# A change to a kernel

A Trainium2 kernel in raw Bass. Each change is traced through the code before it is run; then its result is given, and at the end why.

## The inputs

From the reference program:

~~~python
D_MODEL = 1024
BATCH = 1
SEQ = 256
DEPTH = 2
DEC_BATCH = 8
DEC_SEQ = 8
PAST_LEN = 2048
PAGE_SIZE = 128
N_AB_LAYERS = (DEPTH + 1) // 2
N_C_LAYERS = DEPTH // 2
CONV_W = 4
CHUNK = 64
EPS = 1e-6
GDN_HEADS = D_MODEL // 256
GDN_DK = 128
GDN_DV = 128
GDN_QK = GDN_HEADS * GDN_DK
GDN_V = GDN_HEADS * GDN_DV
GDN_CONV_DIM = 2 * GDN_QK + GDN_V
HG_HEADS = D_MODEL // 256
HG_DK = 128
HG_DV = 128
HG_K = HG_HEADS * HG_DK
HG_V = HG_HEADS * HG_DV
AB_SPLIT = (GDN_CONV_DIM, GDN_V, GDN_HEADS, GDN_HEADS, HG_K, HG_K, HG_V, HG_V)
AB_IN = GDN_CONV_DIM + GDN_V + 2 * GDN_HEADS + 2 * HG_K + 2 * HG_V
AB_OUT = GDN_V + HG_V
SSD_DINNER = 2 * D_MODEL
SSD_HEADDIM = 64
SSD_HEADS = SSD_DINNER // SSD_HEADDIM
SSD_GROUPS = 4
SSD_HPG = SSD_HEADS // SSD_GROUPS
SSD_STATE = 128
SSD_BC = SSD_GROUPS * SSD_STATE
SSD_CONV_DIM = SSD_DINNER + 2 * SSD_BC
SSD_IN = SSD_DINNER + SSD_CONV_DIM + SSD_HEADS
N_EXPERTS = 16
N_EXPERT_GROUPS = 4
TOP_K = 2
D_EXPERT = D_MODEL // 2
~~~

The reference program's inputs, by name, type and shape:

~~~text
x_prompt: float32 [1, 256, 1024]
x_sample: float32 [8, 8, 1024]
c_prompt: float32 [1, 1024]
c_sample: float32 [8, 1024]
state_gdn: float32 [1, 8, 4, 128, 128]
state_gdn_conv: float32 [1, 8, 3, 1536]
state_hgrn: float32 [1, 8, 4, 128, 128]
state_ssd: float32 [1, 8, 32, 64, 128]
state_ssd_conv: float32 [1, 8, 3, 3072]
w_ada: float32 [2, 1024, 6144]
b_ada: float32 [2, 6144]
norm_mix: float32 [2, 1024]
norm_ffn: float32 [2, 1024]
norm_final: float32 [1024]
ab_w_in: float32 [1, 1024, 4104]
ab_conv_w: float32 [1, 4, 1536]
gdn_a_log: float32 [1, 4]
gdn_dt_bias: float32 [1, 4]
gdn_norm: float32 [1, 128]
hgrn_lb_logits: float32 [3, 512]
hgrn_norm: float32 [1, 128]
ab_w_out: float32 [1, 1024, 1024]
ssd_w_in: float32 [1, 1024, 5152]
ssd_conv_w: float32 [1, 4, 3072]
ssd_conv_b: float32 [1, 3072]
ssd_dt_bias: float32 [1, 32]
ssd_a_log: float32 [1, 32]
ssd_d: float32 [1, 32]
ssd_norm: float32 [1, 2048]
ssd_w_out: float32 [1, 2048, 1024]
router_w: float32 [1024, 16]
router_b: float32 [16]
moe_w_gate: float32 [2, 16, 1024, 512]
moe_w_up: float32 [2, 16, 1024, 512]
moe_w_down: float32 [2, 16, 512, 1024]
~~~

## The kernel

This version passes the check below. Parts that the changes do not touch are left out, as marked.

~~~python
from contextlib import ExitStack, contextmanager
import numpy as np
import concourse.bass as bass
from concourse import mybir
ALU = mybir.AluOpType
ACT = mybir.ActivationFunctionType
AX = mybir.AxisListType
F32 = mybir.dt.float32
U32 = mybir.dt.uint32
P = 128
D = 1024
DK = D // P
PROMPT = 256
SEQS, SEQ_LEN = 8, 8
T = PROMPT + SEQS * SEQ_LEN
# ... lines 16 to 18 left out
MODS = 1 + SEQS
TAPS = 4
PAD = TAPS - 1
UPW = PAD + PROMPT + SEQS * (PAD + SEQ_LEN)
CVW = UPW - PAD
EPS = 1e-6
HEADS = 4
TILE_BLOCKS = 2 * HEADS
BLOCKS = TILE_BLOCKS + HEADS // 2
AB_CONV = 12
# ... lines 29 to 40 left out
SLOT = 2048
SLOTS = 8
BANKS = 4
# ... lines 44 to 50 stand in the diff
COND_ROUTE = ([(0, 10), (0, 11)], [(1, 10), (1, 11)])
COND_RANK = ([(1, 0), (1, 1)], [])
PASSES = 8
TILES = 3
# ... lines 55 to 60 left out
N_NORM = N_MOE0 + 2 * 2
N_SSD = N_NORM + 2 * 10 + 2 * 2
N_OUT1 = N_SSD + 8 + 2 * 2
N_LOADS = N_OUT1 + 6 * E
SSD_PAIRS = (0, 1) + (2, 3, 0, 1, 2, 3) + (2, 3, 2, 3) + (2, 0) + (3, 1, 2, 0)
N_GATES = N_NORM + 2 * 6
N_OUTPUT_BANK = 90
def _slots():
    order = list(range(8)) + [10, 11, 0, 1, 2, 3]
    order += [4 + i % 4 for i in range(N_AB + 4 - len(order))]
    order += [i % RING_SLOTS for i in range(len(order), N_MOE0)]
    for q in SSD_PAIRS:
        order += [2 * q, 2 * q + 1]
# ... lines 74 to 77 left out
SMALL = {}
# ... lines 79 to 88 left out
CONST = {}
# ... lines 90 to 95 left out
MOE_CONST = {}
# ... lines 97 to 102 left out
SSD_CONST = {}
# ... lines 104 to 112 left out
    def at(self, sem, more=0):
        v = self.n.get(id(sem), 0) + more
        if id(sem) in self.turn:
            i, per = self.turn[id(sem)]
            v = i * per + v
        return v
    def up(self, sem, k=1):
        self.n[id(sem)] = self.n.get(id(sem), 0) + k
        return self.at(sem)
# ... lines 122 to 130 left out
def spread(ap, axis, n):
    ap = ap.unsqueeze(axis)
    shape = list(ap.shape)
    shape[axis] = n
    return ap.to_broadcast(shape)
def trunk_program(nc, a, out):
    with ExitStack() as ctx:
        def sb(name, cols, parts=P):
            return ctx.enter_context(nc.sbuf_tensor(name, [parts, cols], F32))
        def sem(name):
            return ctx.enter_context(nc.semaphore(name))
# ... lines 142 to 152 left out
        rs = sb("rs", T)
# ... lines 154 to 164 left out
        def W(name):
            at, n = SMALL[name]
            return small[:, at:at + n]
# ... lines 168 to 171 left out
        ident2, seq, own = K("ident2"), K("seq"), K("own")
# ... lines 173 to 175 left out
        psum = [ctx.enter_context(nc.psum_tensor(f"bank{i}", [P, BANK], F32)) for i in range(2 * BANKS)]
        def area(at, cols, parts=P):
# ... lines 178 to 191 left out
        UP0 = lo(AB_CONV * UPW)
        CV0 = lo(4 * 348)
# ... lines 194 to 196 left out
        CO0 = lo(AB_CONV * T)
# ... lines 198 to 203 left out
        QKE = top(N)
        HSA = QKE[:, 0:T]
        assert top.free[0][0] - N + T <= RING_LOW + 2 * SLOT
        ATT, KM, ED0, SSH, SS = top(N), top(SEQS * 2 * P), top(B), top(SEQS * HEADS * P), top(SEQS * HEADS * P)
        U, CT, PROD = (KM[:, i * N:(i + 1) * N] for i in range(3))
# ... lines 209 to 212 left out
        first = Plan((0, ab_free))
# ... lines 214 to 216 left out
        BV, M, MT = LATE[:, 0:BLOCKS * P], LATE[:, BLOCKS * P:BLOCKS * P + N], LATE[:, BLOCKS * P + N:]
# ... lines 218 to 321 left out
        tails_in = sem("tails_in")
# ... lines 323 to 348 left out
        weights_used = sem("weights_used")
        act_full, act_free = sem("act_full"), sem("act_free")
        dve_full, dve_free = sem("dve_full"), sem("dve_free")
# ... lines 352 to 355 left out
        pe_from_dve = sem("pe_from_dve")
        pe_from_act = sem("pe_from_act")
        conv_in_ready = sem("conv_in_ready")
# ... lines 359 to 389 left out
        normed = sem("normed")
        h_scaled = sem("h_scaled")
        h_shifted = sem("h_shifted")
# ... lines 393 to 408 left out
        def _(sp):
            n = Count()
            def load(src):
                i = n.n.get(id(weights_used), 0)
                if LAST_IN_SLOT[i] is not None:
                    sp.wait_ge(weights_used, LAST_IN_SLOT[i] + 1)
                n.up(weights_used)
                sp.dma_start(slot(SLOT_OF[i]), src).then_inc(weights_in[SLOT_OF[i]], 16)
            def load_cond(groups):
                for layer, g_ in groups:
                    load_blocks(a["w_ada"], range(2 * (12 * layer + g_), 2 * (12 * layer + g_) + 2))
            def load_blocks(w, blocks):
                for i in blocks:
                    load(w[i])
# ... lines 423 to 449 left out
            sp.dma_start(x[:, :], a["x_t"]).then_inc(x_in, 16)
            sp.dma_start(cs[:, :], a["c_t"]).then_inc(cond_in, 16)
# ... lines 452 to 460 stand in the diff
            sp.wait_ge(mixer_done, 1)
            sp.wait_ge(stored, 80)
            sp.dma_start(MOE, a["moe_consts"]).then_inc(moe_consts_in, 16)
            load_cond(COND_NORM[0] + COND_ROUTE[0] + COND_RANK[0])
            experts(0)
            sp.wait_ge(weights_used, N_MOE0 - 8)
            sp.dma_start(SSDC, a["ssd_consts"]).then_inc(ssd_consts_in, 16)
            load_cond(COND_NORM[1])
# ... lines 469 to 472 left out
            sp.wait_ge(weights_used, N_NORM + 6)
            state_in(0)
            ssd_in(6)
            sp.wait_ge(weights_used, N_GATES)
# ... lines 477 to 501 left out
        def _(pool_eng):
# ... lines 503 to 507 left out
            pool_eng.dma_start(convst[:, 0:AB_CONV * SEQS * PAD], a["gdn_conv_t"]).then_inc(conv_state_in, 16)
            store(out["gdn_conv"], convnew[:, 0:AB_CONV * MODS * PAD])
            pool_eng.dma_start(convst[:, :], a["ssd_conv_t"]).then_inc(conv_state_in, 16)
            pool_eng.wait_ge(conv_silu, AB_CONV)
            pool_eng.dma_start(levels, a["levels"]).then_inc(levels_in, 16)
            pool_eng.wait_ge(weights_used, 14)
# ... lines 514 to 540 left out
        def _(pe):
            n = Count()
            def bank_for_act():
                i = n.n.get(id(act_full), 0)
                if i >= BANKS:
                    pe.wait_ge(act_free, n.at(act_full, 1 - BANKS))
                n.up(act_full)
                return psum[i % BANKS]
            def bank_for_dve():
                i = n.n.get(id(dve_full), 0)
                if i >= BANKS:
                    pe.wait_ge(dve_free, n.at(dve_full, 1 - BANKS))
                n.up(dve_full)
                return psum[BANKS + i % BANKS]
            def slot_read(full):
                pe.wait_ge(full, n.at(full))
                pe.sem_inc(weights_used, 1)
            def next_slot():
                i = n.n.get(id(weights_used), 0)
                q = SLOT_OF[i]
                n.up(weights_used)
                n.up(weights_in[q], 16)
                pe.wait_ge(weights_in[q], n.at(weights_in[q]))
                return slot(q)
            def from_dve():
                pe.wait_ge(pe_from_dve, n.up(pe_from_dve))
            def from_act():
                pe.wait_ge(pe_from_act, n.up(pe_from_act))
            def projections(rhs, nk, groups, bank, full, between={}, after={}, amid={}):
                for _g in range(groups):
                    ws = [next_slot().rearrange("p (k n) -> p k n", n=BANK) for _ in range(nk // 4)]
                    for mt in range(4):
                        b = bank()
                        for kk in range(nk):
                            mm = pe.matmul(b[:, 0:T], ws[kk // 4][:, kk % 4, mt * P:(mt + 1) * P],
                                           rhs[:, kk * T:(kk + 1) * T], start=(kk == 0), stop=(kk == nk - 1))
                            if mt == 3 and kk % 4 == 3 and kk < nk - 1:
                                mm.then_inc(weights_used, 1)
                            if kk == 3:
                                for stage in amid.get(4 * _g + mt, []):
                                    stage()
                        mm.then_inc(full, 1)
                        if mt == 3:
                            slot_read(full)
# ... lines 585 to 601 stand in the diff
                from_act()
                b = bank_for_dve()
                for mt in range(4):
                    mm = pe.transpose(b[:, mt * P:(mt + 1) * P], cond[:, at * BANK + mt * P:at * BANK + (mt + 1) * P], ident)
                mm.then_inc(dve_full, 1)
            def conditioning(groups):
                for i in range(len(groups)):
                    cond_product()
                    if i:
                        cond_turn()
                if groups:
                    cond_turn()
# ... lines 614 to 619 left out
            def h_ready(kk):
                if kk % 2 == 0:
                    pe.wait_ge(h_scaled, n.up(h_scaled))
                else:
                    pe.wait_ge(h_shifted, n.up(h_shifted))
# ... lines 625 to 635 left out
            def blocks(first, last, width, b, lhs, rhs):
# ... lines 637 to 644 left out
            def turned(bank, full, src):
                for c in range(TILES):
# ... lines 647 to 655 left out
                    mm.then_inc(full, 1)
# ... lines 657 to 670 left out
            def sample_updates(j, kendm, v):
                hp, q4 = divmod(j, 2)
# ... lines 673 to 702 left out
                    i = tile * HEADS + hh
                    mm = pe.matmul(b[:, hh * P:(hh + 1) * P], col(kend, i, P, half(o)), col(v, i, P, half(o)), start=True, stop=True)
                mm.then_inc(dve_full, 1)
# ... lines 706 to 715 stand in the diff
                def token_scalars():
                    from_act()
                    b = bank_for_dve()
                    for c in range(2):
                        pe.matmul(b[:, c * AB_TAIL:(c + 1) * AB_TAIL], HSA[:, c * P:(c + 1) * P], K("tail_sum"), start=True, stop=True)
                    of_half = K("tail_sum").rearrange("p (k q o) -> p o k q", k=2, o=2)
                    for o in range(2):
                        mm = pe.matmul(b[half(o), 2 * AB_TAIL:2 * AB_TAIL + 4].rearrange("p (k q) -> p k q", k=2), HSA[:, PROMPT:T], of_half[:, o], start=True, stop=True)
                    mm.then_inc(dve_full, 1)
                def decay_sums():
# ... lines 726 to 733 left out
                def decay_matrices():
# ... lines 735 to 744 left out
                    b = bank_for_act()
# ... lines 746 to 749 left out
                        mm = pe.matmul(b[half(o), w:2 * w], ones[half(o), 0:C], RB[half(o), TB:N], start=False, stop=True)
                    mm.then_inc(act_full, 1)
                def decays_by_feature():
# ... lines 753 to 759 stand in the diff
                def k_norms():
                    from_dve()
                    head_norms(NR, range(HEADS, 2 * HEADS))
                def q_norms():
                    head_norms(NR, range(HEADS))
                def gram():
                    from_dve()
                    both = CO0[:, 0:2 * B].rearrange("p (two n) -> p two n", two=2)
# ... lines 768 to 780 left out
                def over(bank, full, half_, lhs, rhs):
                    for first, last in runs(half_):
                        blocks(first, last, C, bank(), lhs, rhs).then_inc(full, 1)
# ... lines 784 to 792 left out
                def outer(lv):
                    def stage():
                        mt = (MT, CT)[lv % 2]
# ... lines 796 to 800 left out
                def solved():
                    from_dve()
                    mt = lambda i, o: col(MT if i < TILE_BLOCKS else CT, i, C, half(o))
# ... lines 804 to 809 left out
                    for first, last in ((0, HEADS), (HEADS, TILE_BLOCKS), (TILE_BLOCKS, BLOCKS)):
                        blocks(first, last, P, bank_for_act(), mt, rows(BV)).then_inc(act_full, 1)
                def hgrn_diagonal():
                    pe.wait_ge(hgrn_in, 2)
                    pe.wait_ge(gates_ready, 1)
                    for first, last in runs(1):
                        blocks(first, last, C, bank_for_dve(), lambda i, o: tok(hk, i, o), lambda i, o: tok(hq, i, o)).then_inc(dve_full, 1)
# ... lines 817 to 1055 left out
            def experts(layer):
                tiles = [(c * P, min(P, T - c * P)) for c in range(TILES)]
# ... lines 1058 to 1140 left out
                def down(p_):
# ... lines 1142 to 1144 left out
                    product(banks, lhs, p_, [next_slot(), next_slot()], 0, True, False).then_inc(weights_used, 2)
                    product(banks, lhs, p_, [next_slot(), next_slot()], 2, False, True).then_inc(act_full, 2)
                def down_read():
                    pe.wait_ge(act_full, n.at(act_full))
                    pe.sem_inc(weights_used, 2)
# ... lines 1150 to 1192 left out
            def overflow_pass(layer):
                pe.wait_ge(act_free, n.at(act_full))
                pe.wait_ge(dve_free, n.at(dve_full))
                pe.sem_inc(left_weights_free[layer], 1)
# ... lines 1197 to 1205 left out
                with pe.Fori(0, E) as e:
# ... lines 1207 to 1217 left out
                    for dt_ in range(DK):
                        for f in range(FT):
                            mm = pe.matmul(psum[dt_][:, 0:T], dw[f // 2][:, f % 2, dt_ * P:(dt_ + 1) * P], ACTV[:, f * T:(f + 1) * T],
# ... lines 1221 to 1223 left out
                    pe.sem_inc(left_weights_free[layer], 1)
                pe.wait_ge(left_banks_free[layer], E + 2)
            pe.wait_ge(consts_in, 32)
            norm_sum()
# ... lines 1228 to 1242 stand in the diff
                if layer == 0:
                    conditioning(COND_NORM[0])
                from_dve()
                experts(layer)
        @block.scalar
        def _(act):
            n = Count()
            def bank():
                i = n.n.get(id(act_full), 0)
                n.up(act_full)
                act.wait_ge(act_full, n.at(act_full))
                return psum[i % BANKS]
            def from_dve():
                act.wait_ge(to_act, n.up(to_act))
            def step(ins):
                ins.then_inc(act_step, 1)
                act.wait_ge(act_step, n.up(act_step))
            def tell(what):
                act.sem_inc(what, 1)
            def banks_read():
                act.wait_ge(act_free, n.at(act_full))
            def squares(dst, src):
                from_dve()
                act.activation(dst, src, ACT.Square).then_inc(pe_from_act, 1)
            def table_of(func):
                act.activation(table[:, :], eps, func)
            def squares_of_x(after):
                for kk in range(DK):
# ... lines 1271 to 1279 stand in the diff
            def conditioning(groups):
                for _ in groups:
                    b = bank()
                    i = n.n.get(id(cond_turned), 0)
                    n.up(cond_turned)
                    if i >= 2:
                        act.wait_ge(cond_turned, i - 1)
                    act.activation(cond[:, (i % 2) * BANK:(i % 2 + 1) * BANK], b[:, :], ACT.Copy).then_inc(act_free, 1)
                    banks_read()
                    tell(pe_from_act)
            def root(scale, dst=rs[:, :]):
                b = bank()
# ... lines 1292 to 1298 stand in the diff
                    while done < upto:
                        act.wait_ge(conv_ready, n.up(conv_ready))
                        cv = CV[:, (done % 4) * 348:(done % 4) * 348 + 347]
                        bb = {} if bias is None else {"bias": bias[:, done:done + 1]}
                        act.activation(CO[:, done * T:done * T + PROMPT], cv[:, 0:PROMPT], ACT.Silu, **bb)
                        act.activation(CO[:, done * T + PROMPT:(done + 1) * T].rearrange("p (b l) -> p b l", l=SEQ_LEN),
# ... lines 1305 to 1311 stand in the diff
                    act.activation(up[:, PAD + PROMPT:].rearrange("p (b l) -> p b l", l=PAD + SEQ_LEN)[:, :, PAD:],
# ... lines 1313 to 1331 stand in the diff
                    act.activation(a_exp0, W("gdn_a_log"), ACT.Exp)
                    step(act.activation(SP, SP, ACT.Exp))
                    act.activation(LN, SP, ACT.Ln, bias=one_col).then_inc(to_dve, 1)
                def decay_matrices():
                    b = bank()
                    act.activation(EDM[:, 0:TB], b[:, 0:TB], ACT.Exp).then_inc(act_free, 1)
                    b = bank()
                    act.activation(EB[:, 0:TB], b[:, 0:TB], ACT.Exp).then_inc(act_free, 1)
                    b = bank()
                    act.activation(EXPS.rearrange("p (two n) -> p two n", two=2)[:, :, TB:N], b[:, 0:2 * w].rearrange("p (two n) -> p two n", two=2), ACT.Exp) \
                        .then_inc(act_free, 1)
                def decays_by_feature():
                    from_dve()
                    act.activation(SCE, SCE, ACT.Exp)
                    for at, n_ in ((0, TB), (TB, w)):
                        for o in range(2):
                            b = bank()
# ... lines 1349 to 1355 stand in the diff
                    act.activation(hf[:, i * T:(i + 1) * T], b[:, 0:T], ACT.Sigmoid)
                    act.activation(hk[:, i * T:(i + 1) * T], b[:, 0:T], ACT.Sigmoid, scale=-1.0).then_inc(act_free, 1)
                def kept(dst, scale=1.0):
                    def evict(i):
                        b = bank()
                        act.activation(dst[:, i * T:(i + 1) * T], b[:, 0:T], ACT.Copy, scale=scale).then_inc(act_free, 1)
                    return evict
                def heard():
                    banks_read()
                    tell(hgrn_in)
                def qk_norms():
                    for i in range(2):
                        b = bank()
                        act.activation(NR[:, i * T:(i + 1) * T], b[:, 0:T], ACT.Sqrt, bias=eps).then_inc(act_free, 1)
# ... lines 1370 to 1374 left out
                def inner(lv):
                    def stage():
                        for first, last in runs(1 << lv):
                            b = bank()
                            act.activation(PROD[:, first * C:last * C], b[:, 0:(last - first) * C], ACT.Copy).then_inc(act_free, 1)
# ... lines 1380 to 1394 left out
                def turned(dst):
                    def stage():
                        for first, last in ((0, HEADS), (HEADS, TILE_BLOCKS), (TILE_BLOCKS, BLOCKS)):
                            b = bank()
                            act.activation(dst[:, first * P:last * P], b[:, 0:(last - first) * P], ACT.Copy).then_inc(act_free, 1)
# ... lines 1400 to 1402 left out
                def solved():
                    for at, n_ in ((0, TB), (TB, w)):
                        for o in range(2):
                            b = bank()
                            act.activation(WT[:, o * N + at:o * N + at + n_], b[:, 0:n_], ACT.Copy).then_inc(act_free, 1)
                    for first, last in ((0, HEADS), (HEADS, TILE_BLOCKS), (TILE_BLOCKS, BLOCKS)):
                        b = bank()
                        act.activation(UTOK[:, first * P:last * P], b[:, 0:(last - first) * P], ACT.Copy).then_inc(act_free, 1)
# ... lines 1411 to 1423 left out
                def outputs(dst, c):
                    b = bank()
                    act.activation(dst.rearrange("p (h t) -> p h t", h=HEADS)[:, :, c * C:(c + 1) * C], b[:, 0:HEADS * C].rearrange("p (h n) -> p h n", h=HEADS), ACT.Copy) \
                        .then_inc(act_free, 1)
                def sample_outputs(dst):
                    for o in range(2):
                        b = bank()
                        act.activation(dst.rearrange("p (q o t) -> p o q t", o=2, t=T)[:, o, :, PROMPT:T], b[:, 0:2 * C].rearrange("p (q n) -> p q n", q=2), ACT.Copy) \
                            .then_inc(act_free, 1)
                    banks_read()
                def head_roots(dst):
                    b = bank()
                    act.activation(dst, b[:, 0:T], ACT.Sqrt, scale=1.0 / P, bias=eps).then_inc(act_free, 1)
# ... lines 1437 to 1443 left out
                act.activation(OSQ, OI, ACT.Square).then_inc(pe_from_act, 1)
                b = bank()
                act.activation(OISH, b[:, 0:2 * P], ACT.Copy).then_inc(act_free, 1)
# ... lines 1447 to 1456 left out
            def ssd():
# ... lines 1458 to 1477 left out
                def decays_of_heads(half_):
                    hs = slice(4 * half_, 4 * half_ + 4)
                    for dst in (e0, e1_):
                        b = bank()
                        act.activation(dst[:, hs, :], b[:, :].rearrange("p (h n) -> p h n", h=4), ACT.Exp).then_inc(act_free, 1)
                    b = bank()
                    act.activation(es[:, hs, :], b[0:C, 0:4 * C].rearrange("p (h n) -> p h n", h=4), ACT.Exp).then_inc(act_free, 1)
# ... lines 1485 to 1490 left out
                for gi in range(SG):
# ... lines 1492 to 1501 left out
                    act.activation(S0, b[:, :], ACT.Copy).then_inc(act_free, 1)
# ... lines 1503 to 1511 left out
            def experts(layer):
                b = bank()
                act.activation(HT, b[:, 0:T], ACT.Copy).then_inc(act_free, 1)
# ... lines 1515 to 1517 left out
                act.activation(SCORES, b[:, 0:TILES * E], ACT.Sigmoid).then_inc(act_free, 1)
                banks_read()
                tell(to_dve)
                for c in range(TILES):
                    for i in range(2):
                        b = bank()
                        r = slice(0, P) if c < TILES - 1 else half(i)
                        act.activation(HTOK[r, c * D + i * BANK:c * D + (i + 1) * BANK], b[r, :], ACT.Copy).then_inc(act_free, 1)
# ... lines 1526 to 1528 left out
                def gathered(p_):
                    for i in range(2):
                        b = bank()
                        act.activation(XT[p_ % 2][:, i * BANK:(i + 1) * BANK], b[:, :], ACT.Copy).then_inc(act_free, 1)
                    banks_read()
                    tell(xt_ready)
                def rows_out(p_):
                    for i in range(2):
                        b = bank()
                        act.activation(YE[p_ % 2][:, i * BANK:(i + 1) * BANK], b[:, :], ACT.Copy).then_inc(act_free, 1)
# ... lines 1539 to 1541 left out
                for p_ in range(PASSES):
# ... lines 1543 to 1546 left out
                    act.activation(SILE, b[:, :], ACT.Silu).then_inc(act_free, 1)
                    banks_read()
                    tell(gate_silu)
                    if p_ == 0:
                        for i in range(4):
                            b = bank()
                            act.activation(BC[:, i * T:(i + 1) * T], b[:, 0:T], ACT.Copy).then_inc(act_free, 1)
# ... lines 1554 to 1571 left out
            squares_of_x(False)
            act.wait_ge(cond_in, 16)
            act.activation(cs[:, :], cs[:, :], ACT.Silu).then_inc(pe_from_act, 1)
# ... lines 1575 to 1582 stand in the diff
                else:
                    ssd()
                squares_of_x(True)
                root(1.0 / D)
                if layer == 0:
                    conditioning(COND_NORM[0])
                scaled(layer, 24)
# ... lines 1590 to 1595 left out
        def _(dve):
            n = Count()
            def bank():
                i = n.n.get(id(dve_full), 0)
                n.up(dve_full)
                dve.wait_ge(dve_full, n.at(dve_full))
                return psum[BANKS + i % BANKS]
            def freed(ins):
                ins.then_inc(dve_free, 1)
                dve.wait_ge(dve_free, n.at(dve_full))
            def step(ins):
                ins.then_inc(dve_step, 1)
                dve.wait_ge(dve_step, n.up(dve_step))
            def tell(what):
                dve.sem_inc(what, 1)
# ... lines 1611 to 1618 left out
            def freed_of_act(ins, i):
                ins.then_inc(act_free, 1)
                dve.wait_ge(act_free, i + 1)
            tt, ts, stt, cp = dve.tensor_tensor, dve.tensor_scalar, dve.scalar_tensor_tensor, dve.tensor_copy
            def v3(ap, k_):
                return ap.rearrange("p (k n) -> p k n", k=k_)
            mods = [m_.rearrange("p (f m) -> p f m", m=MODS) for m_ in (mod0[:, :], MOD1)]
            modv = mods[0]
            def conditioning(groups):
                for layer, g_ in groups:
                    mv = mods[layer]
                    bias = W("b_ada")[:, 48 * layer + 4 * g_:48 * layer + 4 * g_ + 4]
                    b = bank()
                    of_group = mv[:, 4 * g_:4 * g_ + 4, :]
                    strips = b[:, :].rearrange("p (f q m) -> p f m q", q=STRIPS, m=STRIP)[:, :, 0:MODS, :]
# ... lines 1634 to 1643 stand in the diff
            def normalise(first):
                xs, hs = (v3(ap[:, :], DK)[:, :, PROMPT:T] for ap in (x, h))
                h4 = hs.rearrange("p k (b l) -> p k b l", l=SEQ_LEN)
                step(tt(hs, xs, spread(rs[:, PROMPT:T], 1, DK), ALU.mult))
                step(tt(h4, h4, spread(modv[:, first + DK:first + 2 * DK, 1:MODS], 3, SEQ_LEN), ALU.mult))
                tt(h4, h4, spread(modv[:, first:first + DK, 1:MODS], 3, SEQ_LEN), ALU.add).then_inc(pe_from_dve, 1)
                def shifted(kk):
                    hp = h[:, kk * T:kk * T + PROMPT]
                    dve.wait_ge(dve_step, n.up(dve_step))
                    ts(hp, hp, modv[:, first + DK + kk, 0:1], modv[:, first + kk, 0:1], ALU.mult, ALU.add).then_inc(h_shifted, 1)
                for kk in range(DK):
                    ins = tt(h[:, kk * T:kk * T + PROMPT], x[:, kk * T:kk * T + PROMPT], rs[:, 0:PROMPT], ALU.mult)
                    if kk % 2 == 0:
                        ins.then_inc(normed, 1)
                        if kk:
                            shifted(kk - 1)
# ... lines 1660 to 1665 stand in the diff
                    ins = stt(h[:, cols], x[:, cols], W("norm_final")[:, kk:kk + 1], rs[:, :], ALU.mult, ALU.mult)
                    if kk % 2:
                        ins.then_inc(out_ready, 1)
            def residual(src, kk, gate, read):
                m0 = modv[:, gate + kk, 0:1]
                ms = spread(modv[:, gate + kk, 1:MODS], 2, SEQ_LEN)
                xk = x[:, kk * T:(kk + 1) * T]
                stt(xk[:, 0:PROMPT], src[:, 0:PROMPT], m0, xk[:, 0:PROMPT], ALU.mult, ALU.add)
                ins = tt(v3(rs[:, PROMPT:T], SEQS), v3(src[:, PROMPT:T], SEQS), ms, ALU.mult)
                read(ins)
                return tt(xk[:, PROMPT:T], xk[:, PROMPT:T], rs[:, PROMPT:T], ALU.add)
            def conv_states(UP, tiles, layer):
                dve.wait_ge(conv_state_in, 16 * (layer + 1))
                upv = v3(UP, tiles)
# ... lines 1680 to 1690 stand in the diff
                        dve.wait_ge(conv_silu, n.up(conv_silu))
                    step(ts(cv, up[:, 0:CVW], w[:, f * TAPS:f * TAPS + 1], None, ALU.mult))
                    for j in range(1, TAPS):
                        ins = stt(cv, up[:, j:j + CVW], w[:, f * TAPS + j:f * TAPS + j + 1], cv, ALU.mult, ALU.add)
                        if j < TAPS - 1:
                            step(ins)
                        else:
                            ins.then_inc(conv_ready, 1)
                n.up(conv_silu, 4)
                dve.wait_ge(conv_silu, n.at(conv_silu))
                upv = v3(UP, tiles)
                new = convnew[:, 0:tiles * MODS * PAD].rearrange("p (k m l) -> p k m l", k=tiles, m=MODS)
                cp(new[:, :, 0, :], upv[:, :, PROMPT:PROMPT + PAD])
                hist = upv[:, :, PAD + PROMPT:].rearrange("p k (b l) -> p k b l", l=PAD + SEQ_LEN)[:, :, :, SEQ_LEN:]
                done(cp(new[:, :, 1:, :], hist), out_ready)
# ... lines 1706 to 1710 left out
            def ab():
# ... lines 1712 to 1743 left out
                def sums_in():
                    b = bank()
                    tt(SCE[:, 0:BLOCKS], b[:, 0:BLOCKS], GB[:, BLOCKS:2 * BLOCKS], ALU.add)
# ... lines 1747 to 1753 stand in the diff
                from_act()
                done(dve.reciprocal(NR, NR), pe_from_dve)
                for buf, scale in ((KT, 1.0), (QT, float(P) ** -0.5)):
                    for i in range(HEADS):
                        b = bank()
                        v = buf[:, i * T:(i + 1) * T]
                        freed(stt(v, v, scale, b[:, 0:T], ALU.mult, ALU.mult))
                tell(pe_from_dve)
                tiles = ((0, HEADS), (HEADS, TILE_BLOCKS), (TILE_BLOCKS, BLOCKS))
# ... lines 1763 to 1790 left out
                for hh in range(HEADS):
                    cols = slice(hh * T, (hh + 1) * T)
# ... lines 1793 to 1803 left out
                def update(lv):
                    ct, mt = ((CT, MT), (MT, CT))[lv % 2]
# ... lines 1806 to 1839 left out
                for hh in range(HEADS):
                    cols = slice(hh * T, (hh + 1) * T)
# ... lines 1842 to 1908 left out
                def sample_updates(j, states, dec):
                    hp, q4 = divmod(j, 2)
# ... lines 1911 to 1961 left out
            def ssd():
# ... lines 1963 to 1986 left out
                def masked_c(gi):
                    Cf = CO1[:, (SX + SG + gi) * T:(SX + SG + gi + 1) * T]
                    four = lambda ap: ap.rearrange("p (a b n) -> p a b n", a=2, n=STRIP)
# ... lines 1990 to 2001 left out
                for gi in range(SG):
# ... lines 2003 to 2011 left out
                    for c in range(TILES):
                        cols = slice(c * BANK, (c + 1) * BANK)
# ... lines 2014 to 2055 left out
            def route(layer):
# ... lines 2057 to 2094 left out
                four = two.rearrange("p (two e r) -> p two e r", two=2, r=E)
# ... lines 2096 to 2128 left out
            def experts(layer):
                route(layer)
                conditioning(COND_ROUTE[layer] + COND_RANK[layer])
                def outputs(half_):
                    for kk in range(4 * half_, 4 * half_ + 4):
# ... lines 2134 to 2136 left out
                        tt(v3(TMP[:, kk * C:(kk + 1) * C], SEQS), v3(b[:, PROMPT:T], SEQS), spread(modv[:, 40 + kk, 1:MODS], 2, SEQ_LEN),
                           ALU.mult).then_inc(dve_free, 1)
                    dve.wait_ge(dve_free, n.at(dve_full))
# ... lines 2140 to 2173 left out
            def overflow_pass(layer):
                m = Count()
                own = left_step[layer]
                def step(ins):
                    ins.then_inc(own, 1)
                    dve.wait_ge(own, m.up(own))
                dve.wait_ge(ye_ready, PASSES * (layer + 1))
                dve.sem_inc(left_ready[layer], 1)
                step(dve.memset(YACC, 0.0))
                for e in range(E):
                    dve.wait_ge(left_full[layer], e + 1)
                    step(cp(COMB[:, e * T:(e + 1) * T], psum[e % (2 * BANKS)][:, 0:T]))
                    if e % (2 * BANKS) == 2 * BANKS - 1:
                        dve.sem_inc(left_banks_free[layer], 1)
                with dve.Fori(0, E) as e:
                    with m.repeat(e, E, {own: 2 * FT + DK}):
# ... lines 2190 to 2194 left out
                        dve.sem_inc(left_hidden[layer], 1)
                        dve.wait_ge(left_outputs[layer], e + 1)
                        for dt_ in range(DK):
                            y = YACC[:, dt_ * T:(dt_ + 1) * T]
                            step(tt(y, psum[dt_][:, 0:T], y, ALU.add))
                        dve.sem_inc(left_banks_free[layer], 1)
                for kk in range(DK):
                    step(residual(YACC[:, kk * T:(kk + 1) * T], kk, 40, step))
            dve.wait_ge(consts_in, 32)
            for layer in range(2):
# ... lines 2205 to 2213 stand in the diff
                else:
                    ssd()
                for kk in range(DK):
                    if layer == 0 and kk < 4:
                        i = N_OUTPUT_BANK + kk
                        residual(bank_of_act(i), kk, 16, lambda ins: freed_of_act(ins, i)).then_inc(x_ready, 1)
                    else:
                        residual(bank(), kk, 16, freed).then_inc(x_ready, 1)
# ... lines 2222 to 2245 left out
def _constants():
    def put(a, name, v):
        at, cols = CONST[name]
# ... lines 2249 to 2260 left out
    put(a, "own", np.tile((np.arange(STRIP)[None, :] // SEQ_LEN == np.arange(4)[:, None]).reshape(1, -1).astype(np.float32), (P, 1)))
    tok = np.arange(T)
    first = np.where(tok < PROMPT, tok % C == 0, (tok - PROMPT) % SEQ_LEN == 0)
# ... lines 2264 to 2270 left out
def _moe_consts(router):
    a = np.zeros((P, MOE_COLS), np.float32)
    def put(name, v):
        at, cols = MOE_CONST[name]
# ... lines 2275 to 2295 left out
def _ssd_consts():
    a = np.zeros((P, SSD_COLS_IN), np.float32)
    def put(name, v):
        at, cols = SSD_CONST[name]
# ... lines 2300 to 2309 left out
    put("own", np.tile((np.arange(STRIP)[None, :] // SEQ_LEN == np.arange(4)[:, None]).reshape(1, -1), (P, 1)))
    row_seq = i % C // SEQ_LEN
    first = 4 * (i % C // STRIP) + 2 * (i // C)
# ... lines 2313 to 2319 left out
def _small(v):
    a = np.zeros((P, SMALL_COLS), np.float32)
    def put(name, x):
        at, cols = SMALL[name]
# ... lines 2324 to 2332 left out
    put("ab_conv_w", taps(v["ab_conv_w"]))
# ... lines 2334 to 2380 left out
~~~

## The check

Each version is built for the chip and then run in the instruction-level simulator with its race detector on. The run must end, and the outputs must be finite and agree with the reference within bounds. A version can fail by a data race, a semaphore race, a deadlock, NaN or inf, wrong values, a read of memory that it has not written, or a refusal by the build. The simulator fills memory that was never written with NaN and refuses most reads of bytes that still belong to an earlier tile.

## Change 1, to the kernel above

~~~diff
--- before.py
+++ after.py
@@ -44,7 +44,7 @@
 BANK = 512
 STRIP = 32
 STRIPS = P // STRIP
-COND_FIRST = [[(0, g) for g in range(4)]]
+COND_FIRST = ([(0, 0), (0, 2)], [(0, 1), (0, 3)])
 COND_LATE = [(0, g) for g in range(4, 10)] + [(1, 2), (1, 3)]
 COND_NORM = ([(1, 4), (1, 5)], [(1, 6), (1, 7)])
 COND_LAST = [(1, 8), (1, 9)]
@@ -452,9 +452,12 @@
             for dst, src in ((const, a["consts"]), (small, a["small"])):
                 sp.dma_start(dst[:, :], src).then_inc(consts_in, 16)
             load_cond(COND_FIRST[0])
+            load_blocks(a["ab_w_in"], [0])
+            load_cond(COND_FIRST[1])
+            load_blocks(a["ab_w_in"], [1])
             for dst, src in ((ab_tail, a["ab_tail"]), (dt_tail, a["dt_tail"])):
                 sp.dma_start(dst[:, :], src).then_inc(tails_in, 16)
-            for g_ in range(8):
+            for g_ in range(1, 8):
                 load_blocks(a["ab_w_in"], range(2 * g_, 2 * g_ + 2))
             load_cond(COND_LATE)
             load_blocks(a["ab_w_out"], range(4))
@@ -585,17 +588,18 @@
                         for stage in after.get(4 * _g + mt, []):
                             stage()
                     conditioning(between.get(_g, []))
-            def cond_product():
+            def cond_product(release=True):
                 b = bank_for_act()
                 for k0 in (0, 4):
                     w = next_slot().rearrange("p (k n) -> p k n", n=BANK)
                     for kk in range(4):
                         mm = pe.matmul(b[kk * STRIP:(kk + 1) * STRIP, :], cs[:, (k0 + kk) * STRIP:(k0 + kk + 1) * STRIP], w[:, kk, :],
                                        start=(k0 == 0), stop=(k0 == 4))
-                    if k0 == 0:
+                    if k0 == 0 and release:
                         mm.then_inc(weights_used, 1)
                 mm.then_inc(act_full, 1)
-                slot_read(act_full)
+                if release:
+                    slot_read(act_full)
             def cond_turn():
                 at = n.n.get(id(cond_turned), 0) % 2
                 n.up(cond_turned)
@@ -706,10 +710,38 @@
             def ab():
                 QT, KT, VT = CO0[:, 0:B], CO0[:, B:2 * B], CO0[:, 2 * B:3 * B]
                 TB = TILE_BLOCKS * C
+                conditioning(COND_FIRST[0])
+                pe.wait_ge(act_free, 3)
+                pe.wait_ge(dve_free, 2)
+                tiles = [psum[1], psum[BANKS], psum[BANKS + 1], psum[2]]
+                first_w = next_slot().rearrange("p (k n) -> p k n", n=BANK)
+                def half_of_tile(mt, w, k0):
+                    for kk in range(k0, k0 + 4):
+                        if mt == 0:
+                            h_ready(kk)
+                        mm = pe.matmul(tiles[mt][:, 0:T], w[:, kk - k0, mt * P:(mt + 1) * P], h[:, kk * T:(kk + 1) * T], start=(kk == 0), stop=(kk == DK - 1))
+                    return mm
+                from_dve()
+                half_of_tile(0, first_w, 0)
+                half_of_tile(1, first_w, 0)
+                cond_product(False)
+                half_of_tile(2, first_w, 0)
+                half_of_tile(3, first_w, 0).then_inc(weights_used, 1)
+                pe.wait_ge(act_full, n.at(act_full))
+                pe.sem_inc(weights_used, 2)
+                cond_product()
+                cond_turn()
+                cond_turn()
+                from_dve()
+                w = next_slot().rearrange("p (k n) -> p k n", n=BANK)
+                for mt, full in enumerate((act_full, dve_full, dve_full, act_full)):
+                    n.up(full)
+                    half_of_tile(mt, w, 4).then_inc(full, 1)
+                slot_read(act_full)
+                pe.wait_ge(tails_in, 32)
                 b = bank_for_act()
                 for kk in range(DK):
                     q = kk % STRIPS
-                    h_ready(kk)
                     mm = pe.matmul(b[q * STRIP:(q + 1) * STRIP, 0:T], ab_tail[:, kk * STRIP:(kk + 1) * STRIP], h[:, kk * T:(kk + 1) * T],
                                    start=(kk < STRIPS), stop=(kk >= STRIPS))
                 mm.then_inc(act_full, 1)
@@ -753,7 +785,7 @@
                     for at, w in ((0, TB), (TB, N - TB)):
                         for o in range(2):
                             pe.matmul(bank_for_act()[:, 0:w], ones[half(o), :], RG[half(o), at:at + w], start=True, stop=True).then_inc(act_full, 1)
-                projections(h, DK, 3, bank_for_act, act_full, {}, {0: [token_scalars], 3: [decay_sums], 4: [decay_matrices], 5: [decays_by_feature]})
+                projections(h, DK, 2, bank_for_act, act_full, {}, {0: [token_scalars], 3: [decay_sums], 4: [decay_matrices], 5: [decays_by_feature]})
                 def qk_norm_sums():
                     from_act()
                     head_norm_sum(SQ, 2 * HEADS)
@@ -1228,15 +1260,11 @@
             from_act()
             for layer in range(2):
                 if layer == 0:
-                    conditioning(COND_FIRST[0])
-                    pe.wait_ge(tails_in, 32)
-                else:
-                    conditioning(COND_NORM[1])
-                from_dve()
-                if layer == 0:
                     ab()
                     projections(h, DK, 1, bank_for_dve, dve_full)
                 else:
+                    conditioning(COND_NORM[1])
+                    from_dve()
                     ssd()
                     ssd_output()
                 norm_sum()
@@ -1271,9 +1299,9 @@
                     if after:
                         act.wait_ge(x_ready, n.up(x_ready))
                     act.activation(SQUARES[:, kk * T:(kk + 1) * T], x[:, kk * T:(kk + 1) * T], ACT.Square).then_inc(squares_ready, 1)
-            def scaled(layer, first):
+            def scaled(layer, first, blocks=range(0, DK, 2)):
                 mv = (mod0[:, :], MOD1)[layer].rearrange("p (f m) -> p f m", m=MODS)
-                for kk in range(0, DK, 2):
+                for kk in blocks:
                     act.wait_ge(normed, n.up(normed))
                     hp = h[:, kk * T:kk * T + PROMPT]
                     act.activation(hp, hp, ACT.Identity, scale=mv[:, first + DK + kk, 0:1], bias=mv[:, first + kk, 0:1]).then_inc(h_scaled, 1)
@@ -1292,7 +1320,7 @@
                 act.activation(dst, b[:, 0:T], ACT.Sqrt, scale=scale, bias=eps).then_inc(act_free, 1)
                 act.wait_ge(act_free, n.at(act_full))
                 tell(to_dve)
-            def conv_inputs(UP, CV, CO, tiles, bias, own, last=None):
+            def conv_inputs(UP, CV, CO, tiles, bias, own, kept=(), heard=None):
                 done = 0
                 def silus(upto):
                     nonlocal done
@@ -1305,7 +1333,7 @@
                                        cv[:, PAD + PROMPT:].rearrange("p (b l) -> p b l", l=PAD + SEQ_LEN)[:, :, 0:SEQ_LEN],
                                        ACT.Silu, **bb).then_inc(conv_silu, 1)
                         done += 1
-                for f in range(tiles):
+                def evict(f):
                     b = bank()
                     up = UP[:, f * UPW:(f + 1) * UPW]
                     act.activation(up[:, PAD:PAD + PROMPT], b[:, 0:PROMPT], ACT.Copy)
@@ -1313,19 +1341,24 @@
                                    b[:, PROMPT:T].rearrange("p (b l) -> p b l", l=SEQ_LEN), ACT.Copy).then_inc(act_free, 1)
                     banks_read()
                     tell(conv_in_ready)
+                for f in kept:
+                    evict(f)
+                if heard is not None:
+                    heard()
+                for f in range(4 if kept else 0, tiles):
+                    evict(f)
                     silus(f - 1)
                     if f in own:
                         own[f]()
-                if last is not None:
-                    last()
                 silus(tiles)
             def ab():
-                b = bank()
-                act.activation(HSA, b[:, 0:T], ACT.Copy).then_inc(act_free, 1)
-                banks_read()
-                tell(pe_from_act)
                 TB = TILE_BLOCKS * C
                 w = N - TB
+                def tail():
+                    b = bank()
+                    act.activation(HSA, b[:, 0:T], ACT.Copy).then_inc(act_free, 1)
+                    banks_read()
+                    tell(pe_from_act)
                 def softplus():
                     from_dve()
                     act.activation(LB[:, 0:12], LB[:, 0:12], ACT.Exp)
@@ -1349,7 +1382,7 @@
                             act.activation(EGR[:, o * N + at:o * N + at + n_], b[:, 0:n_], ACT.Exp).then_inc(act_free, 1)
                     banks_read()
                     tell(to_dve)
-                conv_inputs(UP0, CV0, CO0, AB_CONV, None, {1: softplus, 4: decay_matrices, 5: decays_by_feature})
+                conv_inputs(UP0, CV0, CO0, AB_CONV, None, {5: softplus, 8: decay_matrices, 9: decays_by_feature}, (0, 3), tail)
                 act.activation(SQ, CO0[:, 0:2 * B], ACT.Square).then_inc(pe_from_act, 1)
                 def gates(i):
                     b = bank()
@@ -1575,8 +1608,13 @@
             act.wait_ge(consts_in, 32)
             for layer in range(2):
                 root(1.0 / D)
-                conditioning(COND_NORM[1] if layer else COND_FIRST[0])
-                scaled(layer, 0)
+                if layer:
+                    conditioning(COND_NORM[1])
+                    scaled(layer, 0)
+                else:
+                    for i in range(2):
+                        conditioning(COND_FIRST[i])
+                        scaled(layer, 0, range(4 * i, 4 * i + 4, 2))
                 if layer == 0:
                     ab()
                     n.up(act_full, 4)
@@ -1634,10 +1672,10 @@
                     freed(dve.tensor_reduce(of_group, strips, AX.X, ALU.add))
                     tell(cond_turned)
                     step(tt(of_group, of_group, spread(bias, 2, MODS), ALU.add))
-                    if g_ in (3, 9):
-                        first, name = (8, "norm_mix") if g_ == 3 else (32, "norm_ffn")
-                        gain = W(name)[:, DK * layer:DK * (layer + 1)]
-                        step(stt(mv[:, first:first + DK, :], mv[:, first:first + DK, :], 1.0, spread(gain, 2, MODS), ALU.add, ALU.mult))
+                    if g_ in (2, 3, 8, 9):
+                        at = DK * layer + 4 * (g_ % 2)
+                        gain = W("norm_mix" if g_ < 4 else "norm_ffn")[:, at:at + 4]
+                        step(stt(of_group, of_group, 1.0, spread(gain, 2, MODS), ALU.add, ALU.mult))
             def root_in():
                 from_act()
                 step(dve.reciprocal(rs[:, :], rs[:, :]))
@@ -1660,6 +1698,21 @@
                     else:
                         ins.then_inc(dve_step, 1)
                 shifted(DK - 1)
+            def normalise_by_halves():
+                hs = v3(h[:, :], DK)[:, :, PROMPT:T].rearrange("p k (b l) -> p k b l", l=SEQ_LEN)
+                for kk in range(DK):
+                    cols = slice(kk * T, (kk + 1) * T)
+                    last = tt(h[:, cols], x[:, cols], rs[:, :], ALU.mult)
+                step(last)
+                for i in range(2):
+                    conditioning(COND_FIRST[i])
+                    dve.sem_inc(normed, 2)
+                    four = hs[:, 4 * i:4 * i + 4]
+                    step(tt(four, four, spread(modv[:, DK + 4 * i:DK + 4 * i + 4, 1:MODS], 3, SEQ_LEN), ALU.mult))
+                    tt(four, four, spread(modv[:, 4 * i:4 * i + 4, 1:MODS], 3, SEQ_LEN), ALU.add).then_inc(pe_from_dve, 1)
+                    for kk in range(4 * i + 1, 4 * i + 4, 2):
+                        hp = h[:, kk * T:kk * T + PROMPT]
+                        ts(hp, hp, modv[:, DK + kk, 0:1], modv[:, kk, 0:1], ALU.mult, ALU.add).then_inc(h_shifted, 1)
             def final_norm():
                 for kk in range(DK):
                     cols = slice(kk * T, (kk + 1) * T)
@@ -1680,11 +1733,17 @@
                 dve.memset(upv[:, :, 0:PAD], 0.0)
                 hist = upv[:, :, PAD + PROMPT:].rearrange("p k (b l) -> p k b l", l=PAD + SEQ_LEN)[:, :, :, 0:PAD]
                 step(cp(hist, convst[:, 0:tiles * SEQS * PAD].rearrange("p (k b l) -> p k b l", k=tiles, b=SEQS)))
-            def convolution(UP, CV, tiles, w, own):
+            def convolution(UP, CV, tiles, w, own, kept=()):
+                for f in kept:
+                    b = bank()
+                    up = UP[:, f * UPW:(f + 1) * UPW]
+                    cp(up[:, PAD:PAD + PROMPT], b[:, 0:PROMPT])
+                    freed(cp(up[:, PAD + PROMPT:].rearrange("p (b l) -> p b l", l=PAD + SEQ_LEN)[:, :, PAD:], v3(b[:, PROMPT:T], SEQS)))
                 for f in range(tiles):
                     if f in own:
                         own[f]()
-                    dve.wait_ge(conv_in_ready, n.up(conv_in_ready))
+                    if f not in kept:
+                        dve.wait_ge(conv_in_ready, n.up(conv_in_ready))
                     up = UP[:, f * UPW:(f + 1) * UPW]
                     cv = CV[:, (f % 4) * 348:(f % 4) * 348 + CVW]
                     if f >= 4:
@@ -1747,7 +1806,7 @@
                     cp(SCE[:, 2 * BLOCKS:3 * BLOCKS], GB[:, BLOCKS:2 * BLOCKS])
                     freed(cp(SCE[:, BLOCKS:2 * BLOCKS], b[:, BLOCKS:2 * BLOCKS]))
                     tell(to_act)
-                convolution(UP0, CV0, AB_CONV, W("ab_conv_w"), {1: scalars_in, 3: scalars_out, 5: sums_in})
+                convolution(UP0, CV0, AB_CONV, W("ab_conv_w"), {4: scalars_in, 6: scalars_out, 8: sums_in}, (1, 2))
                 from_act()
                 tt(sq(EDM)[:, 0:TILE_BLOCKS], sq(EDM)[:, 0:TILE_BLOCKS], spread(incl_p, 1, TILE_BLOCKS), ALU.mult)
                 step(tt(sq(EDM)[:, TILE_BLOCKS:], sq(EDM)[:, TILE_BLOCKS:], spread(incl_s, 1, BLOCKS - TILE_BLOCKS), ALU.mult))
@@ -2205,9 +2264,9 @@
                 modv = mods[layer]
                 root_in()
                 if layer == 0:
-                    conditioning(COND_FIRST[0])
-                normalise(0)
-                if layer:
+                    normalise_by_halves()
+                else:
+                    normalise(0)
                     conditioning(COND_NORM[1])
                 if layer == 0:
                     ab()
~~~

### Trace

1. The diff in order:
- COND_FIRST becomes two rounds, groups (0,2) then (1,3).
- SP load order: round one, `ab_w_in` block 0, round two, block 1, tails, then `range(1, 8)`.
- `cond_product(release=True)` can skip its `weights_used` increments.
- PE `ab()` gains the conditioning and a split first projection over psum[1], [4], [5], [2]; `projections` drops from 3 groups to 2; the PE layer loop drops the matching block.
- ACT: `scaled(blocks)`, `conv_inputs(kept, heard)`, `tail`, `own` keys shifted by 4, layer loop in rounds.
- DVE: gain applied per group, `normalise_by_halves`, `convolution(kept)`, keys shifted by 3, layer loop.

2. Load numbers. Round one is loads 0 to 3, block 0 is load 4, round two is loads 5 to 8, block 1 is load 9. `_slots` gives loads 0 to 7 slots 0 to 7, loads 8 and 9 slots 10 and 11, loads 10 to 13 slots 0 to 3, and load 14 slot 4 (`4 + i % 4`, i = 0). PE calls `next_slot` as 0–3, `first_w` 4, `cond_product(False)` 5 and 6, `cond_product()` 7 and 8, `w` 9. The sequence agrees.

3. Do the hand-picked banks match the counters? `norm_sum` takes act index 0, round one indices 1 and 2 (psum[1], [2]), and the turns dve indices 0 and 1 (psum[4], [5]). `pe.wait_ge(act_free, 3)` and `pe.wait_ge(dve_free, 2)` say all of these have been read. Round two takes act 3 and 4 (psum[3], [0]) and dve 2 and 3 (psum[6], [7]). The tiles are then announced as act 5, dve 4, dve 5, act 6, which are psum[1], [4], [5], [2]: the list `tiles`. The tail is act 7, psum[3], with `act_free` at least 4. ACT reads 5 as tile 0, 6 as tile 3, 7 as tail; DVE reads 4 and 5 as tiles 1 and 2. No bank with a half-finished tile takes another group, so the tiles' zero regions stay apart from the rest.

4. Are the h reads ordered? `normalise_by_halves` writes all of h, `step(last)`, then per half: modulation, `dve.sem_inc(normed, 2)`, sample columns ending in `pe_from_dve`, odd prompt columns ending in `h_shifted`. ACT takes `range(0, 4, 2)` after two `normed` counts, and `range(4, 8, 2)` after the next two. PE calls `from_dve()` before each half and `h_ready(kk)` at mt 0, for kk 0–3 and then 4–7. The tail matmul follows all eight. Prompt and sample columns are disjoint between ACT and DVE. Closed.

5. Is the modulation complete for each half? Groups 0 and 2 fill features 0–3 and 8–11; groups 1 and 3 fill 4–7 and 12–15. The gain uses `at = DK * layer + 4 * (g_ % 2)`: g 2 and 8 take the first four columns, g 3 and 9 the last four. `four` uses features 4i and DK + 4i. This agrees, and the order of groups in later rounds does not matter.

6. Does the conv handshake keep count? ACT raises `conv_in_ready` for tiles 0 and 3, then 4 to 11; DVE waits for f = 0 (1), skips 1 and 2, waits for f = 3 (2). Tiles 1 and 2 are copied by DVE itself, ending in `freed`. `scalars_in` at f = 4 reads dve index 6, the token scalars issued after tile 4. ACT's `softplus` after tile 5 needs only `scalars_in` before DVE's f = 4, whose predecessors need nothing later. `scalars_out` at f = 6 feeds `decay_sums` after projected tile 7; `sums_in` at 8 feeds ACT's stage after tile 9. No cycle appears.

7. `cond_turned`: ACT's copies 2 and 3 wait for 1 and 2, both given by DVE round one. PE takes `from_act` twice more before the turns. `tail` tells `pe_from_act` afterwards, for `token_scalars`. Closed.

8. Now the releases of weights. `weights_used` must rise in load order, because SP does `sp.wait_ge(weights_used, LAST_IN_SLOT[i] + 1)`. Round one brings it to 4. Then, in program order: `cond_product(False)`, whose last matmul raises `act_full` to 4; tile halves 2 and 3; `half_of_tile(3, first_w, 0).then_inc(weights_used, 1)`; `pe.wait_ge(act_full, n.at(act_full))`; `pe.sem_inc(weights_used, 2)`. Here `n.at(act_full)` is 1 + 2 + 1 = 4.

9. Does that wait cover half 3? The count 4 comes from the product, which stands before halves 2 and 3. Matmuls complete in program order, so the value 4 is reached eight matmuls before the release of load 4 fires. The wait and the `sem_inc` are sequencer work; the Trainium skill (PSUM page) says the sequencer only waits for earlier instructions to be dispatched, not completed, so an increment there can fire while a matmul is in flight. The TensorE queue holds 64, so all eight can be queued.

10. Values: `weights_used` is 4, the `sem_inc` can make it 6, and half 3's matmul then makes it 7. SP's load 14 into slot 4 waits for 5. That wait can be met by the matmul's +1 or by the unordered +2. In the latter case the DMA into slot 4 may start while tile 2 or 3 still reads `first_w` there. Does any other wait stand between? Between the matmul and the `sem_inc` there is only the `act_full` wait. SP's earlier loads wait for 1 to 4 only; the tails' DMAs carry no wait. Nothing closes it.

11. Comparison with the neighbours: in `slot_read` and `down_read` the awaited `act_full` comes from a matmul issued after, or with, the last counted release, so the order holds there. For load 9, `slot_read(act_full)` awaits tile 3's second half, the last reader. For loads 7 and 8 the second product is issued after everything before it, so its matmul's +1 and its awaited `act_full` come late enough. Only the +2 is loose.

12. Weighing: banks, h, modulation and the conv handshakes hold. The fault is the `sem_inc(weights_used, 2)` that is not ordered with half 3's increment, with SP's wait for 5 able to be met by either. It exists in the order relation on every schedule, and the overwrite of slot 4 would be its data consequence, dependent on timing. The forecast is a semaphore race reported on `weights_used`.

Verdict before the run: it fails with a semaphore race (chance of passing: 22 in 100).

### Result

The version was refused by the build.

~~~text
AssertionError: 
  line 2427, in kernel: trunk_program(nc, a, out)
  line 543, in trunk_program: @block.tensor
  line 1263, in _: ab()
  line 928, in ab: assert n.n[id(act_full)] == N_OUTPUT_BANK
~~~

## Trying a fix

The assertion at line 928 says that PE's `act_full` count is not `N_OUTPUT_BANK`, 90, when `ab()` reaches it. The four conditioning products, `norm_sum` and the tail count as before. The first projection group formerly announced four tiles on `act_full`; the loop over `(act_full, dve_full, dve_full, act_full)` announces two. `projections(h, DK, 2, ...)` adds eight, so twelve became ten and the count is 88. The repair must supply 88 in the constant, because DVE's residual takes its banks from `N_OUTPUT_BANK + kk`; dropping the assertion would leave those reads wrong. Hidden behind it, steps 8 to 10 hold: `sem_inc(weights_used, 2)` is unordered with half 3's increment. That matmul, last of all three weight blocks' readers, should release all three.

~~~diff
--- before.py
+++ after.py
@@ -65,5 +65,5 @@
 SSD_PAIRS = (0, 1) + (2, 3, 0, 1, 2, 3) + (2, 3, 2, 3) + (2, 0) + (3, 1, 2, 0)
 N_GATES = N_NORM + 2 * 6
-N_OUTPUT_BANK = 90
+N_OUTPUT_BANK = 88
 def _slots():
     order = list(range(8)) + [10, 11, 0, 1, 2, 3]
@@ -727,7 +727,5 @@
                 cond_product(False)
                 half_of_tile(2, first_w, 0)
-                half_of_tile(3, first_w, 0).then_inc(weights_used, 1)
-                pe.wait_ge(act_full, n.at(act_full))
-                pe.sem_inc(weights_used, 2)
+                half_of_tile(3, first_w, 0).then_inc(weights_used, 3)
                 cond_product()
                 cond_turn()
~~~

With 88 the assertion holds and the four output banks become psum[0] to psum[3] in turn. Half 3 completes after the product's matmuls, so its +3 takes `weights_used` from 4 to 7 only when loads 4, 5 and 6 are all read. An increment of 2 on a matmul is already used in `down`; 3 is new. The risks are a left-out line that depends on a bank number or on the dropped `last` argument, and faults in blocks not yet built. Chance of passing: 77 in 100.

The patched version passed the check.

The run confirms 88 and, since it ended, that no left-out line needed 90 or the dropped `last` argument, which the forecast had guessed at. The patch cures the fault, both the assertion and the banks DVE reads. That `bank_of_act(i)` is `psum[i % BANKS]` is inferred, since its definition and the matmuls that fill those four banks are left out. The `then_inc(weights_used, 3)` hunk was not run alone, so no run proves its need. The patched version was not run on a chip.

## Why change 1 failed

A constant that fixes a position in a counted bank sequence must move with every announcement added or removed before it. The rule comes from the code: DVE's `freed_of_act(ins, i)` waits on `act_free` for `i + 1`, counted in the order in which PE announces. Before the change every tile of the first group went through `bank_for_act`, so the constant and the count agreed.

On a chip. The build refuses this version, so no program exists and nothing reaches a chip.

The trace in hindsight. Step 3 stopped early. It numbered the hand-picked banks correctly up to "The tail is act 7" but never carried the total on to the constant that depends on it, and step 12's "banks ... hold" rested on that. Step 12's forecast of a reported semaphore race, and the verdict with it, were wrong as well: the assertion stopped the build before the detector could run. The printed constant, the drop from 3 groups to 2, the tuple with two `dve_full` and DVE's `i = N_OUTPUT_BANK + kk` show the shift of two without the assertion.

The semaphore suspicion of steps 8 to 10 recounts correctly. SP's wait for 5 can be met by either increment, and the `sem_inc` of 2 is ordered neither after that wait nor after half 3's release. It was not run, since the build stopped first; that the detector would have reported it is likely only.

The patched version does not have it: one increment of 3 on half 3's last matmul releases the three loads after their last reader.

To carry over. When a change adds, removes or moves announcements in a counted bank sequence, recount that sequence to every constant that hard-codes a position in it, here `N_OUTPUT_BANK`, before looking at finer ordering.
